# A change to a kernel

A Trainium2 kernel in Tile. Each change is traced through the code before it is run; then its result is given, and at the end why.

## The inputs

From the reference program:

~~~python
D_MODEL = 1024
BATCH = 1
SEQ = 512
DEPTH = 1
D_MIX = D_MODEL
D_NSA = D_MIX // 2
D_CONV = D_MIX - D_NSA
HEAD_DIM = 64
N_HEADS = D_NSA // HEAD_DIM
N_KV = 2
REP = N_HEADS // N_KV
KV_W = N_KV * HEAD_DIM
N_GATES = 3 * N_HEADS
D_IN = D_NSA + 6 * KV_W + N_GATES + 3 * D_CONV
L_CMP = 32
S_CMP = 16
L_SLC = 64
N_SEL = 16
WINDOW = 512
Q_BLOCK = 128
CMP_HIDDEN = 256
CONV_W = 3
D_FF = 2816
N_BUCKETS = 32
MAX_DIST = 128
RMS_EPS = 1e-6
NEG = -1e30
FORCE_BONUS = 1e4
kernel_name = "hybrid_nsa_shortconv_convffn_block"
_drawn_inputs = setup_inputs
def setup_inputs(seed: int = 0) -> dict:
    key = jax.random.key(seed)
    ks = jax.random.split(key, 20)
    def nrm(k, shape, scale):
        return jax.random.normal(k, shape, jnp.float32) * scale
    return {
        'x': nrm(ks[0], (BATCH, SEQ, D_MODEL), 1.0),
        'norm_mix_pre': 1.0 + nrm(ks[1], (DEPTH, D_MODEL), 0.05),
        'norm_mix_post': 1.0 + nrm(ks[2], (DEPTH, D_MODEL), 0.05),
        'norm_ffn_pre': 1.0 + nrm(ks[3], (DEPTH, D_MODEL), 0.05),
        'norm_ffn_post': 1.0 + nrm(ks[4], (DEPTH, D_MODEL), 0.05),
        'w_in': nrm(ks[5], (DEPTH, D_MODEL, D_IN), D_MODEL ** -0.5),
        'pe_cmp_k': nrm(ks[6], (DEPTH, L_CMP, HEAD_DIM), 0.5),
        'pe_cmp_v': nrm(ks[7], (DEPTH, L_CMP, HEAD_DIM), 0.5),
        'w_cmp_k1': nrm(ks[8], (DEPTH, L_CMP * HEAD_DIM, CMP_HIDDEN), (L_CMP * HEAD_DIM) ** -0.5),
        'w_cmp_k2': nrm(ks[9], (DEPTH, CMP_HIDDEN, HEAD_DIM), CMP_HIDDEN ** -0.5),
        'w_cmp_v1': nrm(ks[10], (DEPTH, L_CMP * HEAD_DIM, CMP_HIDDEN), (L_CMP * HEAD_DIM) ** -0.5),
        'w_cmp_v2': nrm(ks[11], (DEPTH, CMP_HIDDEN, HEAD_DIM), CMP_HIDDEN ** -0.5),
        'rel_bias': nrm(ks[12], (N_HEADS, N_BUCKETS), 0.5),
        'conv_mix_w': nrm(ks[13], (DEPTH, CONV_W, D_CONV), CONV_W ** -0.5),
        'w_out': nrm(ks[14], (DEPTH, D_MIX, D_MODEL), D_MIX ** -0.5),
        'w_ffn_up': nrm(ks[15], (DEPTH, D_MODEL, 2 * D_FF), D_MODEL ** -0.5),
        'ffn_conv_w': nrm(ks[16], (DEPTH, CONV_W, 2 * D_FF), CONV_W ** -0.5),
        'w_ffn_down': nrm(ks[17], (DEPTH, D_FF, D_MODEL), D_FF ** -0.5),
    }
def setup_inputs(seed=0):
    import zlib
    import numpy as np
    out = dict(_drawn_inputs(seed))
    spreads = {}
    factors = {'pe_cmp_k': 3.597}
    for name, (base, spread) in spreads.items():
        noise = np.random.default_rng([zlib.crc32(name.encode()), seed]).standard_normal(out[name].shape)
        drawn = base * np.exp(spread * noise) if base else spread * noise
        out[name] = jnp.asarray(drawn.astype(out[name].dtype))
    for name, factor in factors.items():
        out[name] = (out[name] * factor).astype(out[name].dtype)
    return out
~~~

## The kernel

This version passes the check below.

~~~python
import math
from contextlib import ExitStack, nullcontext
import numpy as np
import concourse.bass as bass
import concourse.tile as tile
from concourse import mybir
from concourse._compat import with_exitstack
from concourse.masks import make_identity
F32 = mybir.dt.float32
F32R = mybir.dt.float32r
AF = mybir.ActivationFunctionType
ALU = mybir.AluOpType
AX = mybir.AxisListType
S = 512
D = 1024
P = 128
NT = S // P
KT = D // P
HD = 64
NH = 8
NG = 2
NB = 32
NCMP = 31
DFF = 2816
NF = DFF // P
EPS = 1e-6
BIG = 1e30
ORDER = ("c1 q2:4 h0 q2:4 h1 q3:4 h2 q3:4 h3 g0:4 h4 g0:4 h5 x0:4 h6 x0:4 h7 s b0 "
         "g1 x1 b1 g2 x2 b2 g3 x3 b3")
LOADS = "T0 g w T1 T2 w b T3 T4 T5 w T6 T7", "x0 x1 v x2 x3 s0", "s1"
T_TILES = 20
WARM = 8
def f32(ap):
    return ap.bitcast(F32)
class Stream:
    def __init__(self, tc, nc, raw, ring, items, loads=3, splits=2):
        self.tc, self.nc, self.raw, self.ring, self.items = tc, nc, raw, ring, items
        self.loads, self.splits = loads, splits
        self.raws, self.tiles = [], []
        self.at = 0
        self.early = False
        self.pool_lo = set()
        self.pieces = {}
        self.other = {}
    def _load(self):
        n = len(self.raws)
        src, cols, name = self.items[n][:3]
        t = self.raw.tile([P, 1024], F32, tag="raw", name=f"raw_{name}")
        self.nc.sync.dma_start(t[:, :cols], src)
        self.raws.append(t)
    def _split(self):
        n = len(self.tiles)
        _, cols, name = self.items[n][:3]
        pool, tag, bufs = self.other.get(name, (self.ring, "ring", None))
        t = pool.tile([P, 2, 1024], F32R, tag=tag, bufs=bufs, name=f"w_{name}")
        eng = self.nc.gpsimd if name in self.pool_lo else self.nc.vector
        step = self.pieces.get(name, cols)
        for c in range(0, cols, step):
            cs = slice(c, c + step)
            self.nc.scalar.activation(t[:, 0, cs], self.raws[n][:, cs], AF.Copy)
            eng.tensor_tensor(t[:, 1, cs], self.raws[n][:, cs], f32(t[:, 0, cs]), op=ALU.subtract)
        self.tiles.append(t)
    def ahead(self, splits, loads):
        last = len(self.items)
        while len(self.tiles) < min(self.at + splits, last):
            while len(self.raws) <= len(self.tiles):
                self._load()
            with self.tc.high_priority(30) if self.early else nullcontext():
                self._split()
        while len(self.raws) < min(self.at + loads, last):
            self._load()
    def next(self, ahead=None):
        ahead = self.splits if ahead is None else ahead
        self.ahead(1, 1)
        t = self.tiles[self.at]
        self.at += 1
        self.ahead(ahead, ahead + self.loads)
        return t
@with_exitstack
def block_kernel(ctx: ExitStack, tc: tile.TileContext, a, out):
    nc = tc.nc
    MM = nc.tensor.matmul
    act = nc.scalar.activation
    const = ctx.enter_context(tc.tile_pool(name="const", bufs=1))
    rawp = ctx.enter_context(tc.tile_pool(name="rawp", bufs=3))
    ringp = ctx.enter_context(tc.tile_pool(name="ringp", bufs=4))
    hpool = ctx.enter_context(tc.tile_pool(name="hpool", bufs=1))
    ps = ctx.enter_context(tc.tile_pool(name="ps", bufs=1, space=bass.MemoryType.PSUM))
    dram = ctx.enter_context(tc.tile_pool(name="dram", bufs=1, space=bass.MemoryType.DRAM))
    def bank(tag, bufs, name):
        return ps.tile([P, 512], F32, tag=tag, bufs=bufs, name=name)
    mm_bank = lambda name: bank("mm", 3, name)
    sc_bank = lambda name: bank("sc", 2, name)
    pt_bank = lambda name: bank("pt", 2, name)
    o_bank = lambda name: bank("o", 1, name)
    def split(hi, lo, src):
        act(hi, src, AF.Copy)
        nc.vector.tensor_tensor(lo, src, f32(hi), op=ALU.subtract)
    VK = [0, 2, 5, KT]
    items = [(a["w_v"][:, 280 * VK[n]:280 * VK[n + 1]], 280 * (VK[n + 1] - VK[n]), f"v{n}") for n in range(3)]
    wt = lambda n, name: (a["w_t"][n].rearrange("p k c -> p (k c)"), 1024, name)
    c1 = lambda c: (a["w_c1"][c].rearrange("p l c -> p (l c)"), 1024, f"c1_{c}")
    items += [wt(2, "k0"), wt(3, "k1"), wt(0, "c0"), wt(4, "q0"), wt(5, "q1"), wt(1, "c1")]
    named = {"q2": wt(6, "q2"), "q3": wt(7, "q3")}
    named.update({f"h{c}": c1(c) for c in range(8)})
    named.update({f"{n}{c}": wt(8 + 3 * c + k, f"t{n}{c}") for c in range(4) for k, n in enumerate("gxb")})
    steps = {"s": 1, "q2": 8, "q3": 8, "c1": 8}
    steps.update({f"h{c}": 2 for c in range(8)})
    steps.update({f"{n}{c}": 8 for c in range(4) for n in "gxb"})
    order = []
    for what in ORDER.split():
        name, _, count = what.partition(":")
        order.append((name, int(count) if count else steps[name]))
    assert {n for n, _ in order} == set(steps) and all(sum(c for n, c in order if n == k) == v for k, v in steps.items())
    done_by = lambda names: max(sum(c for _, c in order[:n + 1]) for n, (k, _) in enumerate(order) if k in names)
    PRE1, PRE2, TOTAL = done_by(["q2", "q3", "c1"]), done_by(["s"]), sum(steps.values())
    seen = {"c1"}
    for name, _ in order:
        if name not in seen and name in named:
            items.append(named[name])
            seen.add(name)
    OK = [4, 5, 6, 7, 0, 1, 2, 3]
    items += [(a["w_o"][k * P:(k + 1) * P, :], 1024, f"o{k}") for k in OK]
    UP = [m + h * NF for m in range(NF) for h in range(2)]
    items += [(a["w_u"][m].rearrange("p k c -> p (k c)"), 1024, f"u{m}") for m in UP]
    items += [(a["w_d"][f * P:(f + 1) * P, :], 1024, f"d{f}") for f in range(NF)]
    W = Stream(tc, nc, rawp, ringp, items)
    W.pieces["v0"] = 280
    W.pool_lo |= {f"c1_{c}" for c in range(8)}
    def mm3(dst, wh, wl, xh, xl, first, last):
        MM(dst, wh, xh, start=first, stop=False)
        MM(dst, wh, xl, start=False, stop=False)
        MM(dst, wl, xh, start=False, stop=last)
    opool_cm = tc.tile_pool(name="opool", bufs=2)
    opool = opool_cm.__enter__()
    ph1_cm = tc.tile_pool(name="ph1", bufs=1)
    ph1 = ph1_cm.__enter__()
    def r16(name, dt=F32):
        return ph1.tile([P, 4096], dt, tag="r16", bufs=3, name=name)
    def t2(name):
        return ph1.tile([P, 520], F32, tag="t2", bufs=3, name=name)
    startup = tc.manual_schedule()
    startup.__enter__()
    first = const.tile([P, 1], F32, name="first")
    nc.vector.memset(first, 0.0)
    act(first, first, AF.Exp)
    gT = const.tile([P, KT], F32, name="gT")
    xT = r16("xT").rearrange("p (k s) -> p k s", k=KT)
    xt = r16("xt").rearrange("p (t d) -> p t d", t=NT)
    oh = t2("oh")
    relT = const.tile([NB, NH], F32, name="relT")
    zero = ph1.tile([P, S], F32R, tag="pth", bufs=2, name="zero")
    nc.vector.memset(f32(zero), 0.0)
    wu = mm_bank("wu")
    for n in range(WARM):
        MM(wu, zero[:, :P], zero, start=n == 0, stop=n == WARM - 1)
    vec = t2("vec")
    vbig = ph1.tile([NH, P], F32, tag="gz", bufs=1, name="vbig")
    nc.gpsimd.memset(vbig, BIG)
    vd = dram.tile([NH, 640], F32, name="vd")
    vrows = [dram.tile([P, 4 * 640], F32, name=f"vrows{n}") for n in range(2)]
    def load(what):
        if what == "w":
            W.ahead(0, len(W.raws) + 1)
        elif what == "g":
            nc.sync.dma_start(gT, a["g_mix_pre"])
        elif what == "b":
            nc.sync.dma_start(oh[:NB, :S], a["onehot"])
            nc.sync.dma_start(relT, a["relT"])
        elif what == "v":
            nc.sync.dma_start(vd[:, :S], vec[:NH, :S])
            nc.sync.dma_start(vd[:, S:], vbig)
        elif what[0] == "s":
            n = int(what[1])
            nc.sync.dma_start(vrows[n], bass.AP(tensor=vd.tensor, offset=vd.offset + n * 4 * 640,
                                                ap=[[0, P], [1, 4 * 640]]))
        elif what[0] == "T":
            k = int(what[1])
            nc.sync.dma_start(xT[:, k, :], a["xT"][k * P:(k + 1) * P, :])
        else:
            t = int(what[1])
            nc.sync.dma_start(xt[:, t, :], a["x"][t * P:(t + 1) * P, :])
    for what in LOADS[0].split():
        load(what)
    mhalf = const.tile([P, 1], F32, name="mhalf")
    nc.gpsimd.memset(mhalf, -0.5)
    ident = const.tile([P, P], F32, name="ident")
    make_identity(nc, ident)
    zc = [ph1.tile([P, NH, 32], F32, name=f"zc{n}") for n in range(2)]
    bd = ph1.tile([P, 2, 4, P], F32R, name="bd")
    for z in zc:
        nc.gpsimd.memset(z, 0.0)
    nc.gpsimd.memset(f32(bd), 0.0)
    G = const.tile([P, NT, 24], F32, name="G")
    KC = const.tile([P, 2, NG, 32], F32R, name="KC")
    VC = const.tile([P, NG, 2, HD], F32R, name="VC")
    def rstd_of(ss, name):
        r = const.tile([P, 1], F32, tag="rstd", bufs=4, name=name)
        nc.gpsimd.tensor_scalar(r, ss[:, 0:1], ss[:, 1:2], EPS, op0=ALU.add, op1=ALU.add)
        nc.gpsimd.tensor_tensor(r, r, mhalf, op=ALU.pow)
        return r
    def stat(name):
        return const.tile([P, 2], F32, tag="stat", bufs=8, name=name)
    hT = hpool.tile([P, 2, KT, S], F32R, name="hT", tag="hT")
    def transposed(dst, t, src, name):
        for q in range(2):
            tr = pt_bank(f"tr_{name}_{t}_{q}")
            for k in range(4):
                nc.tensor.transpose(tr[:, k * P:(k + 1) * P],
                                    src[:, (4 * q + k) * P:(4 * q + k + 1) * P], ident)
            ks, tok = slice(4 * q, 4 * q + 4), slice(t * P, (t + 1) * P)
            split(dst[:, 0, ks, tok], dst[:, 1, ks, tok], tr.rearrange("p (k c) -> p k c", k=4))
    V2 = ph1.tile([P, NT, 2, NG, 2, HD], F32R, name="V2")
    R = const.tile([P, 2, NT], F32, name="R")
    Rb = ph1.tile([P, S], F32, name="Rb")
    ones = ph1.tile([P, P], F32, tag="ptl", bufs=2, name="ones")
    nc.gpsimd.memset(ones, 1.0)
    pvs = [o_bank("pv0"), sc_bank("pv1"), sc_bank("pv2"), pt_bank("pv3")]
    wv = []
    for k in range(KT):
        act(hT[:, 0, k, :], xT[:, k, :], AF.Copy, scale=gT[:, k:k + 1])
        nc.vector.scalar_tensor_tensor(hT[:, 1, k, :], xT[:, k, :], gT[:, k:k + 1], f32(hT[:, 0, k, :]),
                                       op0=ALU.mult, op1=ALU.subtract)
        if k == 1:
            pb = mm_bank("pb")
            MM(pb[:NH, :], relT, oh[:NB, :S], start=True, stop=True)
        if k == 3:
            act(vec[:NH, :S], pb[:NH, :], AF.Copy, scale=-1.0)
            for what in LOADS[1].split():
                load(what)
        if k == 6:
            W.ahead(1, 1)
        if k in VK:
            wv.append(W.next(0))
        w, kk = wv[-1], k - VK[len(wv) - 1]
        mv = w[:, :, kk * 280:kk * 280 + 280]
        for t in range(NT):
            pv, tok = pvs[t][:, :280], slice(t * P, (t + 1) * P)
            MM(pv, hT[:, 0, k, tok], mv[:, 0], start=k == 0, stop=False)
            MM(pv, hT[:, 1, k, tok], mv[:, 0], start=False, stop=False)
            MM(pv, hT[:, 0, k, tok], mv[:, 1], start=False, stop=k == KT - 1)
    dgs = ph1.tile([P, S], F32, tag="pth", bufs=2, name="dgs")
    for what in LOADS[2].split():
        load(what)
    def square1(t):
        ss = stat(f"ss_{t}")
        act(xt[:, t, :], xt[:, t, :], AF.Square, scale=1.0 / 32.0, accum_out=ss[:, 0:1])
        nc.gpsimd.tensor_scalar(ss[:, 0:1], ss[:, 0:1], 1.0, EPS, op0=ALU.mult, op1=ALU.add)
        nc.gpsimd.tensor_tensor(R[:, 0, t:t + 1], ss[:, 0:1], mhalf, op=ALU.pow)
        nc.vector.tensor_scalar(dgs[:, t * P:(t + 1) * P], ident, R[:, 0, t:t + 1], None, op0=ALU.mult)
    def proj_steps(p, w, k0=0, k1=KT):
        for k in range(k0, k1):
            c = slice(k * P, (k + 1) * P)
            mm3(p, w[:, 0, c], w[:, 1, c], hT[:, 0, k, :], hT[:, 1, k, :], k == 0, k == KT - 1)
            yield
    def proj(name, ahead=None):
        p = mm_bank(f"pp_{name}")
        for _ in proj_steps(p, W.next(ahead)):
            pass
        return p
    W.ahead(2, 3)
    for t in range(NT):
        square1(t)
    W.ahead(3, 3)
    pk = [proj("k0", 0), proj("k1", 0)]
    pc0 = pt_bank("pp_c0")
    wq = W.next(0)
    W.ahead(1, 2)
    for _ in proj_steps(pc0, wq, 0, 3):
        pass
    prb = mm_bank("prb")
    MM(prb, ones, dgs, start=True, stop=True)
    act(Rb, prb, AF.Copy)
    for _ in proj_steps(pc0, wq, 3, KT):
        pass
    nc.vector.tensor_scalar(R[:, 1], R[:, 0], -1.0, None, op0=ALU.mult)
    U = r16("U").rearrange("p (h u) -> p h u", h=NH)
    for n, v in enumerate(vrows):
        nc.sync.dma_start(U[:, 4 * n:4 * n + 4, :], bass.AP(tensor=v.tensor, offset=v.offset + P - 1,
                                                            ap=[[4 * 640 - 1, P], [640, 4], [1, S]]))
    def v_out(t):
        pv = pvs[t]
        r = R[:, 0, t:t + 1]
        src = pv[:, :256].rearrange("p (b d) -> p b d", d=HD)
        v2 = V2[:, t].rearrange("p b g s d -> p (b g) s d")
        act(v2[:, :, 0, :], src, AF.Copy, scale=r)
        nc.vector.scalar_tensor_tensor(v2[:, :, 1, :], src, r, f32(v2[:, :, 0, :]), op0=ALU.mult, op1=ALU.subtract)
        e = const.tile([P, 24], F32, tag="ge", bufs=2, name=f"ge_{t}")
        act(e, pv[:, 256:280], AF.Exp, scale=R[:, 1, t:t + 1])
        nc.vector.tensor_scalar(e, e, 1.0, None, op0=ALU.add)
        nc.vector.reciprocal(G[:, t, :], e)
    startup.__exit__(None, None, None)
    convw = const.tile([P, 4, 3], F32, name="convw")
    ffnw = const.tile([P, 2 * NF, 3], F32, name="ffnw")
    peT = const.tile([P, 2, 16], F32, name="peT")
    nc.sync.dma_start(peT, a["pe"])
    nc.sync.dma_start(convw, a["conv_w"])
    nc.sync.dma_start(ffnw, a["ffn_w"])
    rmask = const.tile([P, 1], F32, name="rmask")
    nc.gpsimd.memset(rmask, 1.0)
    nc.gpsimd.memset(rmask[:NCMP], 0.0)
    def normed(p, name):
        t = t2(name)[:, :S]
        nc.vector.tensor_tensor(t, p, Rb, op=ALU.mult)
        return t
    KK = r16("KK", F32R).rearrange("p (g s j b c) -> p g s j b c", g=NG, s=2, j=NT, b=2)
    for b in range(2):
        t = normed(pk[b], f"kt{b}")
        for g in range(NG):
            own = slice(g * HD, (g + 1) * HD)
            oth = slice((1 - g) * HD, (2 - g) * HD)
            src = t[own, :].rearrange("p (j c) -> p j c", j=NT)
            split(KK[own, g, 0, :, b, :], KK[own, g, 1, :, b, :], src)
            nc.sync.dma_start(f32(KK[oth, g, :, :, b, :]), f32(KK[own, g, :, :, b, :]))
    for t in range(NT):
        v_out(t)
    Q2 = r16("Q2", F32R).rearrange("p (h t) -> p h t", h=NH)
    def queries(qa, p):
        p = normed(p, f"qt{qa}")
        for e in range(2):
            own = slice(e * HD, (e + 1) * HD)
            oth = slice((1 - e) * HD, (2 - e) * HD)
            h = 2 * qa + e
            act(Q2[own, h, :], p[own, :], AF.Copy, scale=-0.125)
            nc.vector.scalar_tensor_tensor(Q2[oth, h, :], p[own, :], -0.125, f32(Q2[own, h, :]),
                                           op0=ALU.mult, op1=ALU.subtract)
    X = opool.tile([P, 16, 2, 2, NG, 32], F32R, tag="o16", name="X")
    nc.vector.memset(f32(X[:, :, :, :, :, NCMP:]), 0.0)
    def blocks(kv, p):
        p = normed(p, f"ct{kv}")
        for lh in range(2):
            x32 = ph1.tile([P, 8, NG, 32], F32, tag="t2", bufs=3, name=f"x32_{kv}_{lh}")
            for lp in range(2):
                for g in range(NG):
                    src = p[g * HD:(g + 1) * HD, :]
                    v = bass.AP(tensor=src.tensor, offset=src.offset + lp + 16 * lh,
                                ap=[src.ap[0], [2, 8], [16, NCMP]])
                    pev = peT[lp * HD:(lp + 1) * HD, kv, lh * 8:lh * 8 + 8]
                    nc.vector.tensor_tensor(
                        x32[lp * HD:(lp + 1) * HD, :, g, :NCMP], v,
                        pev[:, :, None].to_broadcast([HD, 8, NCMP]), op=ALU.add)
            ls = slice(lh * 8, lh * 8 + 8)
            split(X[:, ls, kv, 0, :, :NCMP], X[:, ls, kv, 1, :, :NCMP], x32[:, :, :, :NCMP])
    blocks(0, pc0)
    for qa in range(2):
        queries(qa, proj(f"q{qa}"))
    phs = {}
    def hidden_steps(c):
        if c == 0:
            phs[0] = mm_bank("ph")
        w = W.next()
        for l in range(2):
            l2 = 2 * c + l
            for kv in range(2):
                xs = X[:, l2, kv].rearrange("p s g n -> p (s g n)")
                for s in range(2):
                    cc = slice(l * 512 + kv * 256, l * 512 + kv * 256 + 256)
                    MM(phs[0][:, kv * 256:kv * 256 + 256], xs, w[:, s, cc],
                       start=l2 == 0 and kv == 0 and s == 0, stop=l2 == 15 and kv == 1 and s == 1)
            yield
    def second_layer():
        w2 = ph1.tile([P, 2, 2, HD], F32, tag="gz", bufs=1, name="w2")
        nc.sync.dma_start(w2, a["w_c2"])
        ph = phs[0]
        g1 = t2("g1")
        act(g1[:HD, :S], ph[HD:, :], AF.Copy)
        nc.vector.tensor_tensor(g1[:HD, :S], ph[:HD, :], g1[:HD, :S], op=ALU.add)
        act(g1[:HD, :S], g1[:HD, :S], AF.Gelu_apprx_tanh)
        pg = pt_bank("pg")
        for n in range(4):
            nc.tensor.transpose(pg[:, n * HD:(n + 1) * HD], g1[:HD, n * P:(n + 1) * P], ident[:HD, :HD])
        GT = ph1.tile([P, 2, HD], F32, tag="t2", bufs=3, name="GT")
        GV = ph1.tile([P, 2, NG, 4, 32], F32, tag="t2", bufs=3, name="GV")
        pgv = pg[:, :256].rearrange("p (v f c) -> p v f c", v=2, f=2)
        nc.vector.tensor_copy(GT, pgv[:, 0])
        for g in range(NG):
            nc.vector.tensor_copy(GV[:, :, g], pgv[:, 1, :, None, 32 * g:32 * g + 32].to_broadcast([P, 2, 4, 32]))
        pc = pt_bank("pc")
        for hf in range(2):
            MM(pc[:HD, :HD], w2[:, hf, 0, :], GT[:, hf, :], start=hf == 0, stop=hf == 1)
        split(KC[:HD, 0], KC[:HD, 1], pc[:HD, :HD].rearrange("p (g n) -> p g n", g=NG))
        nc.sync.dma_start(f32(KC[HD:]), f32(KC[:HD]))
        for g in range(NG):
            pvc = pt_bank(f"pvc{g}")
            for hf in range(2):
                MM(pvc[:, :HD], GV[:, hf, g].rearrange("p r n -> p (r n)"), w2[:, hf, 1, :],
                   start=hf == 0, stop=hf == 1)
            split(VC[:, g, 0, :], VC[:, g, 1, :], pvc[:, :HD])
    def c1_steps():
        p = mm_bank("pp_c1")
        yield from proj_steps(p, W.next())
        blocks(1, p)
    def q_steps(qa):
        p = mm_bank(f"pp_q{qa}")
        yield from proj_steps(p, W.next())
        queries(qa, p)
    def s_steps():
        second_layer()
        yield
    oTc = opool.tile([P, 2, 4, S], F32R, tag="o16", name="oTc")
    oTn = opool.tile([P, 2, 4, S], F32R, tag="o16", name="oTn")
    cz, ct = {}, {}
    def g_steps(c):
        p = mm_bank(f"pcg{c}")
        yield from proj_steps(p, W.next())
        z = cz[c] = t2(f"cz{c}")
        nc.vector.tensor_tensor(z[:, 2:S + 2], p, Rb, op=ALU.mult)
        nc.gpsimd.memset(z[:, :2], 0.0)
    def x_steps(c):
        p = mm_bank(f"pxt{c}")
        yield from proj_steps(p, W.next())
        z = cz[c]
        nc.vector.tensor_tensor(z[:, 2:S + 2], p, z[:, 2:S + 2], op=ALU.mult)
        nc.gpsimd.tensor_tensor(z[:, 2:S + 2], z[:, 2:S + 2], Rb, op=ALU.mult)
        t = ct[c] = t2(f"ct{c}")[:, :S]
        nc.gpsimd.tensor_scalar(t, z[:, 2:S + 2], convw[:, c, 2:3], 1.0, op0=ALU.mult, op1=ALU.mult)
        for tap in (1, 0):
            nc.vector.scalar_tensor_tensor(t, z[:, tap:S + tap], convw[:, c, tap:tap + 1], t,
                                           op0=ALU.mult, op1=ALU.add)
        nc.gpsimd.tensor_tensor(t, t, Rb, op=ALU.mult)
    def b_steps(c):
        p = mm_bank(f"pbg{c}")
        yield from proj_steps(p, W.next())
        nc.vector.tensor_tensor(ct[c], p, ct[c], op=ALU.mult)
        split(oTc[:, 0, c, :], oTc[:, 1, c, :], ct[c])
    kinds = {"q": q_steps, "h": hidden_steps, "g": g_steps, "x": x_steps, "b": b_steps}
    def work():
        live = {}
        for name, count in order:
            if name not in live:
                live[name] = (c1_steps() if name == "c1" else s_steps() if name == "s"
                              else kinds[name[0]](int(name[1:])))
            left[name] = left.get(name, steps[name]) - count
            for _ in range(count):
                next(live[name])
                yield
            if not left[name]:
                next(live[name], None)
    left = {}
    filler = work()
    def fill(n):
        for _ in range(n):
            next(filler, None)
    zs, pcs = {}, {}
    def compressed_scores(i):
        pcs[i] = sc_bank(f"pcs{i}")
        pcv = pcs[i].rearrange("p (h s n) -> p h s n", h=NH, s=2)
        for h in range(NH):
            MM(pcv[:, h], Q2[:, h, i * P:(i + 1) * P], KC[:, :, h // 4, :],
               start=True, stop=True)
    def compressed_softmax(i):
        nv = 8 * i + 7
        z = zs[i] = zc[i % 2]
        if i < 2:
            nc.gpsimd.memset(z[:, :, nv:], 0.0)
        pcv = pcs[i].rearrange("p (h s n) -> p h s n", h=NH, s=2)
        zv = z[:, :, :nv]
        u0 = 384 - P * i + 31
        uv = U[:, :, u0:u0 + 16 * (nv - 1) + 1:16]
        nc.vector.tensor_tensor(zv, pcv[:, :, 0, :nv], uv, op=ALU.add)
        nc.vector.tensor_tensor(zv, pcv[:, :, 1, :nv], zv, op=ALU.add)
        m = const.tile([P, NH], F32, tag="cm", bufs=2, name=f"cm{i}")
        nc.vector.tensor_reduce(m, zv, axis=AX.X, op=ALU.min)
        nc.vector.tensor_tensor(zv, zv, m[:, :, None].to_broadcast([P, NH, nv]), op=ALU.subtract)
        act(zv, zv, AF.Exp, scale=-1.0)
        sm = const.tile([P, NH], F32, tag="csm", bufs=2, name=f"csm{i}")
        nc.vector.tensor_reduce(sm, zv, axis=AX.X, op=ALU.add)
        nc.vector.reciprocal(sm, sm)
        gv = G[:, i, :].rearrange("p (h b) -> p h b", b=3)[:, :, 0]
        nc.vector.tensor_tensor(sm, sm, gv, op=ALU.mult)
        if i == 0:
            nc.vector.tensor_scalar(sm, sm, rmask, None, op0=ALU.mult)
        nc.vector.tensor_tensor(zv, zv, sm[:, :, None].to_broadcast([P, NH, nv]), op=ALU.mult)
    class Part:
        def __init__(self, i, g, bs):
            self.i, self.g, self.bs, self.n = i, g, bs, f"{i}{g}{bs[0]}"
            self.p, self.nk = {}, P * (i + 1)
            nb = len(bs)
            self.sums = const.tile([P, 4, nb], F32, tag=f"sums{nb}", bufs=2, name=f"sums{self.n}")
            self.mins = const.tile([P, 4, nb], F32, tag=f"mins{nb}", bufs=2, name=f"mins{self.n}")
        def score(self, r):
            i, g, nk = self.i, self.g, self.nk
            h = 4 * g + r
            q = Q2[:, h, i * P:(i + 1) * P]
            sc = sc_bank(f"sc{self.n}{r}")
            p = self.p[r] = ph1.tile([P, S], F32, tag="P", bufs=8, name=f"P{self.n}{r}")
            n = nk * len(self.bs)
            for s in range(2):
                k = KK[:, g, s, :i + 1, self.bs[0], :] if i else KK[:, g, s, 0].rearrange("p b c -> p (b c)")
                MM(sc[:, :n], q, k, start=s == 0, stop=s == 1)
            for b in range(len(self.bs)):
                v = p[:, b * nk:(b + 1) * nk]
                m = self.mins[:, r, b:b + 1]
                nc.vector.tensor_tensor_reduce(v, sc[:, b * nk:(b + 1) * nk], U[:, h, 384 - P * i:S], 1.0, 3e38,
                                               ALU.add, ALU.min, m)
                act(v, v, AF.Exp, bias=m, scale=-1.0, accum_out=self.sums[:, r, b:b + 1])
        def scale(self, r0=0, r1=4):
            i, g, nk, bs = self.i, self.g, self.nk, self.bs
            sums = self.sums[:, r0:r1]
            nc.vector.reciprocal(sums, sums)
            gv = G[:, i, 12 * g:12 * g + 12].rearrange("p (r b) -> p r b", b=3)
            nc.vector.tensor_tensor(sums, sums, gv[:, r0:r1, 1 + bs[0]:2 + bs[-1]], op=ALU.mult)
            for r in range(r0, r1):
                for b in range(len(bs)):
                    v = self.p[r][:, b * nk:(b + 1) * nk]
                    if r == 0:
                        nc.gpsimd.tensor_scalar(v, v, self.sums[:, r, b:b + 1], 1.0, op0=ALU.mult, op1=ALU.mult)
                    else:
                        act(v, v, AF.Copy, scale=self.sums[:, r, b:b + 1])
        def chunks(self):
            return [(b, j) for b in range(len(self.bs)) for j in range(self.i + 1)]
        def turn(self, b, j):
            tr = pt_bank(f"tr{self.n}{b}{j}")
            c0 = b * self.nk + j * P
            for r in range(4):
                nc.tensor.transpose(tr[:, r * P:(r + 1) * P], self.p[r][:, c0:c0 + P], ident)
            pth = ph1.tile([P, S], F32R, tag="pth", bufs=2, name=f"pth{self.n}{b}{j}")
            ptl = ph1.tile([P, S], F32R, tag="ptl", bufs=2, name=f"ptl{self.n}{b}{j}")
            split(pth, ptl, tr)
            return pth, ptl
        def pv(self, o, b, j, pt, first):
            v = V2[:, j, self.bs[b], self.g].rearrange("p s d -> p (s d)")
            MM(o, v, pt[0], start=first, stop=False)
            MM(o, v, pt[1], start=False, stop=False)
    def compressed_turn(i, g):
        tr = pt_bank(f"trc{i}{g}")
        nc.tensor.transpose(tr[:, :P], zs[i][:, 4 * g:4 * g + 4, :].rearrange("p r n -> p (r n)"), ident)
        if i == 0:
            for r in range(4):
                rows = slice(32 * r, 32 * r + 32)
                split(bd[rows, 0, r, :], bd[rows, 1, r, :], tr[rows, :P])
            return
        zt = ph1.tile([P, 2, P], F32R, tag="gz", bufs=1, name=f"zt{i}{g}")
        split(zt[:, 0, :], zt[:, 1, :], tr[:, :P])
        for r in range(4):
            rows = slice(32 * r, 32 * r + 32)
            nc.sync.dma_start(f32(bd[rows, :, r, :]), f32(zt[rows]))
    def compressed_pv(o, g):
        vc = VC[:, g].rearrange("p s d -> p (s d)")
        for s in range(2):
            MM(o, vc, bd[:, s].rearrange("p r c -> p (r c)"), start=False, stop=s == 1)
    def finish(o, i, g):
        tok = slice(i * P, (i + 1) * P)
        t = t2(f"olo{i}{g}")
        act(t[:HD, :S], o[HD:, :], AF.Copy)
        ov = o[:HD, :].rearrange("p (k e c) -> p k e c", e=2, c=P)
        tv = t[:HD, :S].rearrange("p (k e c) -> p k e c", e=2, c=P)
        f = ph1.tile([P, 2, P], F32, tag="gz", bufs=1, name=f"fin{i}{g}")
        for e in range(2):
            nc.vector.tensor_tensor(f[e * HD:(e + 1) * HD], ov[:, :, e, :], tv[:, :, e, :], op=ALU.add)
        split(oTn[:, 0, 2 * g:2 * g + 2, tok], oTn[:, 1, 2 * g:2 * g + 2, tok], f)
    parts = []
    for i in range(NT - 1, -1, -1):
        for g in range(NG):
            parts += [(i, g, (0, 1))] if i == 0 else [(i, g, (0,)), (i, g, (1,))]
    nsteps = len(parts)
    W.early = True
    cur = Part(*parts[0])
    for r in range(4):
        cur.score(r)
        if r % 2:
            cur.scale(r - 1, r + 1)
    o = None
    done = 0
    for n, (i, g, bs) in enumerate(parts):
        nxt = Part(*parts[n + 1]) if n + 1 < nsteps else None
        first, last = bs[0] == 0, bs[-1] == 1
        if n < 2:
            want = (PRE1, PRE2)[n]
        else:
            want = PRE2 + int((TOTAL - PRE2) * ((n - 1) / (nsteps - 2)) ** 1.3)
        inner = int((want - done) * 0.6) if n != 1 else 0
        fill(want - done - inner)
        done = want
        if n == 1:
            compressed_scores(i)
            compressed_softmax(i)
        if first:
            o = o_bank(f"o{i}{g}")
        if last and g == 1 and i:
            compressed_scores(i - 1)
            compressed_softmax(i - 1)
        todo = cur.chunks()
        pend = None
        for m in range(max(4, len(todo))):
            share = inner * (m + 1) // 4 - inner * m // 4 if m < 4 else 0
            if nxt and m < 4:
                nxt.score(m)
                fill(share // 2)
                share -= share // 2
                if m % 2:
                    nxt.scale(m - 1, m + 1)
            pt = None
            if m < len(todo):
                pt = cur.turn(*todo[m])
                if m == 0 and (first if n > 1 else last):
                    compressed_turn(i, g)
            fill(share)
            if pend:
                cur.pv(o, *pend, first and pend[:2] == todo[0])
            pend = (*todo[m], pt) if pt else None
        if pend:
            cur.pv(o, *pend, first and pend[:2] == todo[0])
        if last:
            compressed_pv(o, g)
            finish(o, i, g)
        cur = nxt
    fill(1000)
    ph1_cm.__exit__(None, None, None)
    late = ctx.enter_context(tc.tile_pool(name="late", bufs=1, reuse_waits="tile", side="right"))
    x1 = late.tile([P, NT, D], F32, name="x1")
    h2T = hpool.tile([P, 2, KT, S], F32R, tag="hT", name="h2T")
    LAST_O, LAST = 5, 3
    def token_major(w_tiles, ys, acts, on_half, on_tile, order):
        for t in range(NT):
            for hf in range(2):
                for w, k in zip(w_tiles, order):
                    one(ys[t, hf], acts, w, k, t, hf, False, k == order[-1])
                on_half(t, hf)
            on_tile(t)
    def one(y, acts, w, k, t, hf, first, last):
        oh_, ol_ = acts(k, t)
        cs = slice(hf * 512, (hf + 1) * 512)
        MM(y, oh_, w[:, 0, cs], start=first, stop=False)
        MM(y, ol_, w[:, 0, cs], start=False, stop=False)
        MM(y, oh_, w[:, 1, cs], start=False, stop=last)
    with tc.tile_pool(name="ph2", bufs=1, reuse_waits="tile") as ph2:
        g1t = ph2.tile([P, D], F32, name="g1t")
        g2t = ph2.tile([P, D], F32, name="g2t")
        nc.sync.dma_start(g1t, a["g_mix_post"].broadcast_to([P, D]))
        nc.sync.dma_start(g2t, a["g_ffn_pre"].broadcast_to([P, D]))
        nc.sync.dma_start(x1, a["x"].rearrange("(t p) d -> p t d", p=P))
        for k in OK[-LAST_O:]:
            W.other[f"o{k}"] = (ph2, "wl", LAST_O)
        def oacts(k, t):
            o_ = oTn if k < 4 else oTc
            tok = slice(t * P, (t + 1) * P)
            return o_[:, 0, k % 4, tok], o_[:, 1, k % 4, tok]
        banks = {(0, 0): pt_bank, (0, 1): pt_bank, (1, 0): mm_bank, (1, 1): mm_bank,
                 (2, 0): mm_bank, (2, 1): o_bank, (3, 0): sc_bank, (3, 1): sc_bank}
        sweep = [(1, 0), (1, 1), (2, 0), (3, 0), (3, 1), (0, 0), (0, 1), (2, 1)]
        ys = {th: banks[th](f"y{th[0]}{th[1]}") for th in sweep}
        for n, k in enumerate(OK[:-LAST_O]):
            w = W.next()
            for th in sweep:
                one(ys[th], oacts, w, k, *th, n == 0, False)
        ssq, tts = {}, {}
        def half_done(t, hf):
            if hf == 0:
                ssq[t] = stat(f"ssy{t}")
                tts[t] = ph2.tile([P, D], F32, tag="tt", bufs=3, name=f"tt{t}")
            cs = slice(hf * 512, (hf + 1) * 512)
            junk = ph2.tile([P, S], F32, tag="junk", bufs=2, name=f"jk{t}{hf}")
            act(junk, ys[t, hf], AF.Square, scale=1.0 / 32.0, accum_out=ssq[t][:, hf:hf + 1])
            nc.vector.tensor_tensor(tts[t][:, cs], ys[t, hf], g1t[:, cs], op=ALU.mult)
            if hf == 0 and t >= 2:
                transposed(h2T, t - 2, tts[t - 2], "h2")
        def tile_done(t):
            r = rstd_of(ssq[t], f"rsy{t}")
            s2 = stat(f"ss2_{t}")
            for hf in range(2):
                cs = slice(hf * 512, (hf + 1) * 512)
                nc.vector.scalar_tensor_tensor(x1[:, t, cs], tts[t][:, cs], r, x1[:, t, cs],
                                               op0=ALU.mult, op1=ALU.add)
                act(tts[t][:, cs], x1[:, t, cs], AF.Square, scale=1.0 / 32.0, accum_out=s2[:, hf:hf + 1])
            r = rstd_of(s2, f"rs2_{t}")
            nc.vector.scalar_tensor_tensor(tts[t], x1[:, t, :], r, g2t, op0=ALU.mult, op1=ALU.mult)
        W.ahead(LAST_O + 2, LAST_O + 3)
        wl = [W.next(2) for _ in range(LAST_O)]
        token_major(wl, ys, oacts, half_done, tile_done, OK[-LAST_O:])
        def up_mm(pu, w, cols):
            for k in range(KT):
                c = slice(k * P, (k + 1) * P)
                mm3(pu[:, cols], w[:, 0, c], w[:, 1, c], h2T[:, 0, k, cols], h2T[:, 1, k, cols],
                    k == 0, k == KT - 1)
        early = []
        W.ahead(3, 6)
        for n in range(4):
            w = W.next(max(3 - n, 1))
            pu = (mm_bank if n < 3 else o_bank)(f"pu{n}")
            up_mm(pu, w, slice(0, 256))
            early.append((w, pu))
            if n in (1, 2):
                transposed(h2T, n + 1, tts[n + 1], "h2")
        for w, pu in early:
            up_mm(pu, w, slice(256, 512))
    opool_cm.__exit__(None, None, None)
    ph3 = ctx.enter_context(tc.tile_pool(name="ph3", bufs=1, reuse_waits="tile"))
    aT = ph3.tile([P, NF, 2, S], F32R, name="aT")
    def cv(name):
        return ph3.tile([P, S], F32, tag="cv", bufs=6, name=name)
    def up_conv(m, pu):
        t = cv(f"cv{m}")
        act(t, pu, AF.Copy, scale=ffnw[:, m, 2:3])
        nc.vector.scalar_tensor_tensor(t[:, 1:], pu[:, :S - 1], ffnw[:, m, 1:2], t[:, 1:], op0=ALU.mult, op1=ALU.add)
        nc.vector.scalar_tensor_tensor(t[:, 2:], pu[:, :S - 2], ffnw[:, m, 0:1], t[:, 2:], op0=ALU.mult, op1=ALU.add)
        return t
    ts = {}
    for n, m in enumerate(UP):
        if n < len(early):
            pu = early[n][1]
        else:
            w = W.next()
            pu = mm_bank(f"pu{n}")
            up_mm(pu, w, slice(0, S))
        ts[m] = up_conv(m, pu)
        if m >= NF:
            f = m - NF
            tg, tu = ts[f], ts[m]
            act(tg, tg, AF.Gelu_apprx_tanh)
            nc.vector.tensor_tensor(tg, tg, tu, op=ALU.mult)
            split(aT[:, f, 0, :], aT[:, f, 1, :], tg)
    def dacts(f, t):
        tok = slice(t * P, (t + 1) * P)
        return aT[:, f, 0, tok], aT[:, f, 1, tok]
    banks = {(0, 0): pt_bank, (0, 1): pt_bank, (1, 0): o_bank, (1, 1): sc_bank,
             (2, 0): sc_bank, (2, 1): mm_bank, (3, 0): mm_bank, (3, 1): mm_bank}
    ys = {th: banks[th](f"z{th[0]}{th[1]}") for th in banks}
    for f in range(NF - LAST):
        w = W.next()
        for th in banks:
            one(ys[th], dacts, w, f, *th, f == 0, False)
    gpo = ph3.tile([P, D], F32, name="gpo")
    nc.sync.dma_start(gpo, a["g_ffn_post"].broadcast_to([P, D]))
    fin = {}
    def half_done(t, hf):
        if hf == 0:
            fin[t] = stat(f"ssz{t}")
        junk, tt = cv(f"jz{t}{hf}"), cv(f"tz{t}{hf}")
        act(junk, ys[t, hf], AF.Square, scale=1.0 / 32.0, accum_out=fin[t][:, hf:hf + 1])
        nc.vector.tensor_tensor(tt, ys[t, hf], gpo[:, hf * 512:(hf + 1) * 512], op=ALU.mult)
        fin[t, hf] = tt
    def tile_done(t):
        r = rstd_of(fin[t], f"rsz{t}")
        for hf in range(2):
            cs = slice(hf * 512, (hf + 1) * 512)
            nc.vector.scalar_tensor_tensor(fin[t, hf], fin[t, hf], r, x1[:, t, cs], op0=ALU.mult, op1=ALU.add)
            nc.sync.dma_start(out[t * P:(t + 1) * P, cs], fin[t, hf])
    wl = [W.next(1) for _ in range(LAST)]
    token_major(wl, ys, dacts, half_done, tile_done, list(range(NF - LAST, NF)))
def _bucket_onehot():
    d = np.arange(S)
    df = np.maximum(d, 1).astype(np.float32)
    large = 16 + (np.log(df / np.float32(16)) / np.float32(math.log(8.0)) * np.float32(16)).astype(np.int32)
    bucket = np.where(d < 16, d, np.minimum(large, NB - 1))
    m = np.zeros((NB, S), np.float32)
    m[bucket, S - 1 - d] = 1.0
    return m
def _layout(i):
    w = i["w_in"][0]
    def cols(c0, n=P):
        return w[:, c0:c0 + n].reshape(KT, P, n).transpose(1, 0, 2)
    order = [512, 640, 768, 1024] + [P * q for q in range(4)]
    for c in range(4):
        order += [1816 + P * c, 2328 + P * c, 1304 + P * c]
    w_v = np.concatenate([cols(896), cols(1152, 152)], axis=2).reshape(P, KT * 280)
    c1 = np.stack([i["w_cmp_k1"][0].reshape(16, P, 256), i["w_cmp_v1"][0].reshape(16, P, 256)], axis=2)
    c2 = np.stack([i["w_cmp_k2"][0].reshape(2, P, HD), i["w_cmp_v2"][0].reshape(2, P, HD)], axis=2)
    pe = np.stack([i["pe_cmp_k"][0].reshape(16, P).T, i["pe_cmp_v"][0].reshape(16, P).T], axis=1)
    arrays = {
        "x": i["x"][0],
        "xT": i["x"][0].T,
        "g_mix_pre": i["norm_mix_pre"][0].reshape(KT, P).T, "g_mix_post": i["norm_mix_post"],
        "g_ffn_pre": i["norm_ffn_pre"], "g_ffn_post": i["norm_ffn_post"],
        "w_t": np.stack([cols(c) for c in order]),
        "w_v": w_v,
        "w_c1": c1.reshape(8, 2, P, 512).transpose(0, 2, 1, 3),
        "w_c2": c2.transpose(1, 0, 2, 3),
        "pe": pe,
        "relT": i["rel_bias"].T,
        "onehot": _bucket_onehot(),
        "conv_w": i["conv_mix_w"][0].reshape(3, 4, P).transpose(2, 1, 0),
        "ffn_w": i["ffn_conv_w"][0].reshape(3, 2 * NF, P).transpose(2, 1, 0),
        "w_o": i["w_out"][0],
        "w_u": i["w_ffn_up"][0].reshape(KT, P, 2 * NF, P).transpose(2, 1, 0, 3),
        "w_d": i["w_ffn_down"][0],
    }
    return {k: np.ascontiguousarray(v) for k, v in arrays.items()}
def kernel(**inputs):
    import concourse.bacc as bacc
    from concourse.bass_utils import run_bass_kernel_spmd
    arrays = _layout({k: np.asarray(v) for k, v in inputs.items()})
    nc = bacc.Bacc("TRN2", target_bir_lowering=False, num_devices=1)
    a = {k: nc.dram_tensor(f"in_{k}", v.shape, mybir.dt.from_np(v.dtype), kind="ExternalInput").ap()
         for k, v in arrays.items()}
    out = nc.dram_tensor("out_0", (S, D), F32, kind="ExternalOutput").ap()
    with tile.TileContext(nc) as tc:
        block_kernel(tc, a, out)
    r = run_bass_kernel_spmd(nc, [{f"in_{k}": v for k, v in arrays.items()}], core_ids=[0])
    return r.results[0]["out_0"].reshape(1, S, D)
~~~

## The check

Each version is built for the chip and then run in the instruction-level simulator with its race detector on. The run must end, and the outputs must be finite and agree with the reference within bounds. A version can fail by a data race, a semaphore race, a deadlock, NaN or inf, wrong values, a read of memory that it has not written, or a refusal by the build. The simulator fills memory that was never written with NaN and refuses most reads of bytes that still belong to an earlier tile. Tile gives a tile its slot at its first write; tiles of one tag take their slots in the order in which the code first writes them, while other ready work may be reordered; a deadlock over slots is found when the kernel is built.

## Change 1, to the kernel above

~~~diff
--- before.py
+++ after.py
@@ -23,6 +23,8 @@
 NCMP = 31
 DFF = 2816
 NF = DFF // P
+NJ = NF // 2
+DJ = [list(range(j, min(j + 2, NJ))) for j in range(0, NJ, 2)]
 EPS = 1e-6
 BIG = 1e30
 ORDER = ("c1 q2:4 h0 q2:4 h1 q3:4 h2 q3:4 h3 g0:4 h4 g0:4 h5 x0:4 h6 x0:4 h7 s b0 "
@@ -42,17 +44,28 @@
         self.pool_lo = set()
         self.pieces = {}
         self.other = {}
+        self.made = {}
+        self.cap = 10000
     def _load(self):
         n = len(self.raws)
         src, cols, name = self.items[n][:3]
         t = self.raw.tile([P, 1024], F32, tag="raw", name=f"raw_{name}")
-        self.nc.sync.dma_start(t[:, :cols], src)
+        if isinstance(src, list):
+            for at, part in src:
+                self.nc.sync.dma_start(t[:, at:at + 512], part)
+        else:
+            self.nc.sync.dma_start(t[:, :cols], src)
         self.raws.append(t)
     def _split(self):
         n = len(self.tiles)
         _, cols, name = self.items[n][:3]
         pool, tag, bufs = self.other.get(name, (self.ring, "ring", None))
         t = pool.tile([P, 2, 1024], F32R, tag=tag, bufs=bufs, name=f"w_{name}")
+        if name in self.made:
+            for cs, src in self.made[name](self.raws[n], t):
+                self.part(t, cs, src)
+            self.tiles.append(t)
+            return
         eng = self.nc.gpsimd if name in self.pool_lo else self.nc.vector
         step = self.pieces.get(name, cols)
         for c in range(0, cols, step):
@@ -60,8 +73,11 @@
             self.nc.scalar.activation(t[:, 0, cs], self.raws[n][:, cs], AF.Copy)
             eng.tensor_tensor(t[:, 1, cs], self.raws[n][:, cs], f32(t[:, 0, cs]), op=ALU.subtract)
         self.tiles.append(t)
+    def part(self, t, cs, src):
+        self.nc.scalar.activation(t[:, 0, cs], src, AF.Copy)
+        self.nc.vector.tensor_tensor(t[:, 1, cs], src, f32(t[:, 0, cs]), op=ALU.subtract)
     def ahead(self, splits, loads):
-        last = len(self.items)
+        last = min(len(self.items), self.cap)
         while len(self.tiles) < min(self.at + splits, last):
             while len(self.raws) <= len(self.tiles):
                 self._load()
@@ -123,7 +139,11 @@
     items += [(a["w_o"][k * P:(k + 1) * P, :], 1024, f"o{k}") for k in OK]
     UP = [m + h * NF for m in range(NF) for h in range(2)]
     items += [(a["w_u"][m].rearrange("p k c -> p (k c)"), 1024, f"u{m}") for m in UP]
-    items += [(a["w_d"][f * P:(f + 1) * P, :], 1024, f"d{f}") for f in range(NF)]
+    wd = lambda f, n: a["w_d"][f * P:(f + 1) * P, n * 512:(n + 1) * 512]
+    items += [(a["w_d"][2 * j * P:(2 * j + 1) * P, :], 1024, f"da{j}") for j in range(NJ)]
+    items += [([(0, wd(2 * j + 1, 1)), (512, wd(2 * j, 1))], 1024, f"db{j}") for j in range(NJ)]
+    items += [([(0, wd(2 * j + 1, 0))], 1024, f"dc{j}") for j in range(NJ)]
+    items += [([(512 * n, wd(2 * j + 1, 1)) for n, j in enumerate(js)], 512 * len(js), f"dd{js[0]}") for js in DJ]
     W = Stream(tc, nc, rawp, ringp, items)
     W.pieces["v0"] = 280
     W.pool_lo |= {f"c1_{c}" for c in range(8)}
@@ -686,7 +706,35 @@
             up_mm(pu, w, slice(256, 512))
     opool_cm.__exit__(None, None, None)
     ph3 = ctx.enter_context(tc.tile_pool(name="ph3", bufs=1, reuse_waits="tile"))
-    aT = ph3.tile([P, NF, 2, S], F32R, name="aT")
+    sb = ph3.tile([P, NJ, 2, 256], F32, name="sb")
+    sc_ = ph3.tile([P, NJ, 2, 256], F32, name="sc")
+    def acts_tile(name):
+        return ph3.tile([P, 2, 2, 256], F32R, tag="ah", bufs=NJ, name=name)
+    ah = {}
+    lo_, hi_ = slice(0, 512), slice(512, 1024)
+    tres, late_t1 = [], []
+    def made_a(j):
+        def f(raw, t):
+            if not tres:
+                late_t1.append((j, raw, t))
+                return [(lo_, raw[:, lo_])]
+            nc.gpsimd.tensor_tensor(tres[j], raw[:, hi_], raw[:, lo_], op=ALU.subtract)
+            return (lo_, raw[:, lo_]), (hi_, tres[j])
+        return f
+    def made_b(j):
+        def f(raw, t):
+            nc.gpsimd.tensor_tensor(raw[:, hi_], raw[:, lo_], raw[:, hi_], op=ALU.subtract)
+            nc.gpsimd.tensor_tensor(tres[j], raw[:, lo_], tres[j], op=ALU.subtract)
+            return (lo_, raw[:, hi_]), (hi_, tres[j])
+        return f
+    def made_c(j):
+        def f(raw, t):
+            nc.gpsimd.tensor_tensor(tres[j], raw[:, lo_], tres[j], op=ALU.subtract)
+            return (lo_, raw[:, lo_]), (hi_, tres[j])
+        return f
+    for j in range(NJ):
+        W.made[f"da{j}"], W.made[f"db{j}"], W.made[f"dc{j}"] = made_a(j), made_b(j), made_c(j)
+    W.cap = next(n for n, x in enumerate(W.items) if x[2] == "da0") + 3
     def cv(name):
         return ph3.tile([P, S], F32, tag="cv", bufs=6, name=name)
     def up_conv(m, pu):
@@ -708,27 +756,89 @@
             f = m - NF
             tg, tu = ts[f], ts[m]
             act(tg, tg, AF.Gelu_apprx_tanh)
-            nc.vector.tensor_tensor(tg, tg, tu, op=ALU.mult)
-            split(aT[:, f, 0, :], aT[:, f, 1, :], tg)
-    def dacts(f, t):
-        tok = slice(t * P, (t + 1) * P)
-        return aT[:, f, 0, tok], aT[:, f, 1, tok]
-    banks = {(0, 0): pt_bank, (0, 1): pt_bank, (1, 0): o_bank, (1, 1): sc_bank,
-             (2, 0): sc_bank, (2, 1): mm_bank, (3, 0): mm_bank, (3, 1): mm_bank}
-    ys = {th: banks[th](f"z{th[0]}{th[1]}") for th in banks}
-    for f in range(NF - LAST):
-        w = W.next()
-        for th in banks:
-            one(ys[th], dacts, w, f, *th, f == 0, False)
+            jj = f // 2
+            if f % 2 == 0:
+                nc.vector.tensor_tensor(tg, tg, tu, op=ALU.mult)
+                even = tg.rearrange("p (m c) -> p m c", m=2)
+                nc.gpsimd.tensor_tensor(sb[:, jj, 0], even[:, 0], even[:, 1], op=ALU.subtract)
+            else:
+                odd = sc_[:, jj]
+                nc.vector.tensor_tensor(odd.rearrange("p m c -> p (m c)"), tg, tu, op=ALU.mult)
+                nc.gpsimd.tensor_tensor(even[:, 1], even[:, 1], odd[:, 1], op=ALU.add)
+                nc.gpsimd.tensor_tensor(sb[:, jj, 1], even[:, 1], even[:, 0], op=ALU.subtract)
+                t = ah["a", jj] = acts_tile(f"aa{jj}")
+                split(t[:, 0], t[:, 1], even)
+    W.cap = 10000
+    whole = hpool.tile([P, 16, 512], F32, tag="hT", name="tres")
+    tres += [whole[:, j] for j in range(NJ)]
+    spare = [whole[:, 12 + n] for n in range(4)]
+    for j, raw, t in late_t1:
+        nc.gpsimd.tensor_tensor(tres[j], raw[:, hi_], raw[:, lo_], op=ALU.subtract)
+        W.part(t, hi_, tres[j])
+    def acts_ready(ph, j):
+        if ph == "a" or (ph, j) in ah:
+            return
+        t = ah[ph, j] = acts_tile(f"a{ph}{j}")
+        if ph == "d":
+            js = DJ[j]
+            n = slice(0, len(js))
+            split(t[:, 0, n], t[:, 1, n], sb[:, js[0]:js[-1] + 1, 1])
+        else:
+            src = sb if ph == "b" else sc_
+            split(t[:, 0], t[:, 1], src[:, j])
+            if ph == "b":
+                nc.gpsimd.tensor_tensor(sb[:, j, 1], sc_[:, j, 0], sb[:, j, 1], op=ALU.subtract)
+    bx = [pt_bank(f"zx{m}") for m in range(2)]
+    by = [sc_bank(f"zy{m}") for m in range(2)]
+    bw = [mm_bank(f"zw{m}") for m in range(2)]
+    bz = [mm_bank("zz0"), o_bank("zz1")]
+    def prod(bk, m, t, x, n, first, last):
+        cs = slice(n * 512, (n + 1) * 512)
+        tok = slice(m * P, (m + 1) * P)
+        MM(bk[m], x[:, 0, n, tok], t[:, 0, cs], start=first, stop=False, skip_group_check=True)
+        MM(bk[m], x[:, 1, n, tok], t[:, 0, cs], start=False, stop=False, skip_group_check=True)
+        MM(bk[m], x[:, 0, n, tok], t[:, 1, cs], start=False, stop=last, skip_group_check=True)
+    def phase(ph, banks, opens, skew):
+        tiles = []
+        def second(j):
+            for m in range(2):
+                prod(banks[1], m, tiles[j], ah[ph, j], 1, opens[1] and j == 0, j == NJ - 1)
+        for j in range(NJ):
+            w = W.next()
+            acts_ready(ph, j)
+            tiles.append(w)
+            for m in range(2):
+                prod(banks[0], m, w, ah[ph, j], 0, opens[0] and j == 0, j == NJ - 1)
+            if j == skew:
+                for i in range(skew):
+                    second(i)
+            if j >= skew:
+                second(j)
+            nxt = {"a": "b", "b": "c", "c": "d"}[ph]
+            if j + 1 < NJ:
+                acts_ready(ph, j + 1)
+            elif ph != "c":
+                acts_ready(nxt, 0)
     gpo = ph3.tile([P, D], F32, name="gpo")
     nc.sync.dma_start(gpo, a["g_ffn_post"].broadcast_to([P, D]))
+    phase("a", (bx, by), (True, True), 2)
+    c1, c57, c2 = [], [], []
+    for m in range(2):
+        c1.append(spare[m])
+        act(c1[m], bx[m], AF.Copy)
+    for m in range(2):
+        c57.append(spare[2 + m])
+        act(c57[m], by[m], AF.Copy)
+    phase("b", (bw, bx), (True, False), 1)
     fin = {}
-    def half_done(t, hf):
-        if hf == 0:
+    def half_done(t, hf, y, other):
+        if t not in fin:
             fin[t] = stat(f"ssz{t}")
-        junk, tt = cv(f"jz{t}{hf}"), cv(f"tz{t}{hf}")
-        act(junk, ys[t, hf], AF.Square, scale=1.0 / 32.0, accum_out=fin[t][:, hf:hf + 1])
-        nc.vector.tensor_tensor(tt, ys[t, hf], gpo[:, hf * 512:(hf + 1) * 512], op=ALU.mult)
+        cs = slice(hf * 512, (hf + 1) * 512)
+        tt, junk = cv(f"tz{t}{hf}"), cv(f"jz{t}{hf}")
+        nc.vector.tensor_tensor(tt, y, other, op=ALU.add)
+        act(junk, tt, AF.Square, scale=1.0 / 32.0, accum_out=fin[t][:, hf:hf + 1])
+        nc.vector.tensor_tensor(tt, tt, gpo[:, cs], op=ALU.mult)
         fin[t, hf] = tt
     def tile_done(t):
         r = rstd_of(fin[t], f"rsz{t}")
@@ -736,8 +846,47 @@
             cs = slice(hf * 512, (hf + 1) * 512)
             nc.vector.scalar_tensor_tensor(fin[t, hf], fin[t, hf], r, x1[:, t, cs], op0=ALU.mult, op1=ALU.add)
             nc.sync.dma_start(out[t * P:(t + 1) * P, cs], fin[t, hf])
-    wl = [W.next(1) for _ in range(LAST)]
-    token_major(wl, ys, dacts, half_done, tile_done, list(range(NF - LAST, NF)))
+    for m in range(2):
+        nc.vector.tensor_tensor(c57[m], bw[m], c57[m], op=ALU.add)
+    for m in range(2):
+        c2.append(cv(f"c2{m}"))
+        act(c2[m], bx[m], AF.Copy)
+        nc.vector.tensor_tensor(c57[m], bx[m], c57[m], op=ALU.add)
+    phase("c", (bz, bw), (True, False), 1)
+    tail = len(DJ) - 2
+    tiles = []
+    for n, js in enumerate(DJ):
+        w = W.next(2)
+        tiles.append(w)
+        acts_ready("d", n)
+        if n + 1 < len(DJ):
+            acts_ready("d", n + 1)
+        if n < tail:
+            for m in range(2):
+                for i in range(len(js)):
+                    prod(by, m, w, ah["d", n], i, False, False)
+        if n == 0:
+            for m in range(2):
+                t = 2 + m
+                fin[t] = stat(f"ssz{t}")
+                half_done(t, 0, bw[m], c2[m])
+        if n == 1:
+            for m in range(2):
+                t = 2 + m
+                tt, junk = cv(f"tz{t}1"), cv(f"jz{t}1")
+                act(junk, c57[m], AF.Square, scale=1.0 / 32.0, accum_out=fin[t][:, 1:2])
+                nc.vector.tensor_tensor(tt, c57[m], gpo[:, 512:], op=ALU.mult)
+                fin[t, 1] = tt
+                tile_done(t)
+        if n == 2:
+            for m in range(2):
+                half_done(m, 0, bz[m], c1[m])
+    for m in range(2):
+        for n in range(tail, len(DJ)):
+            for i in range(len(DJ[n])):
+                prod(by, m, tiles[n], ah["d", n], i, False, n == len(DJ) - 1 and i == len(DJ[n]) - 1)
+        half_done(m, 1, by[m], c2[m])
+        tile_done(m)
 def _bucket_onehot():
     d = np.arange(S)
     df = np.maximum(d, 1).astype(np.float32)
~~~

### Trace

1. The hunks, in order.
- `NJ = 11`; `DJ` = [0,1],[2,3],[4,5],[6,7],[8,9],[10].
- `Stream` gains `made`, `cap`, list sources and `part`.
- The w_d items become da0..10, db0..10, dc0..10 and dd0,2,..,10.
- `aT` gives way to `sb`, `sc_` and tag `ah` (bufs 11). The `made_*` functions and `W.cap` are new.
- The up loop forms sums and differences. `whole` takes tag `hT`.
- Eight banks `bx, by, bw, bz` serve three phases and a tail; `half_done` and the output code change.

2. Is the algebra the same product? Let A11, A21 be even f for tokens 0-255 and 256-511, and A12, A22 odd f. B11, B12 are even rows and B21, B22 odd rows.
- The up loop gives `sb[...,0]` = A11-A21 = S3, `even[:,1]` = A21+A22 = S1, and `sb[...,1]` = S1-A11 = S2. "aa" holds (A11, S1).
- made_a gives B11 and T1 = B12-B11.
- made_b has raw = [B22|B12], so raw hi = B22-B12 = T3 and tres = B22-T1 = T2. The tile is [T3|T2].
- made_c gives B21 and B21-T2 = -T4.
- dd gives B22.

3. Products.
- Phase a: bx = A11·B11 = P1, by = S1·T1 = P5.
- Phase b: bw = S3·T3 = P7, bx += S2·T2 = P6.
- Phase c: bz = A12·B21 = P2, bw += A22·(-T4).
- Tail: by += S4·B22, with `sb[:, j, 1]` = A12-S2 = S4.
- Outputs: bz+c1 = P2+P1 = C11. by+c2 = P5+P3+(P1+P6) = C12. bw+c2 = P7-P4+P1+P6 = C21. c57 = P5+P7+P1+P6 = C22.

These are Winograd's forms with right signs. Tiles 2+m receive C21 and C22, tiles m receive C11 and C12.

4. Overwritten sources. S1 overwrites A21 in `even[:,1]` after `sb[:, jj, 0]` read it. `split(t[:,0], t[:,1], even)` comes last. S4 overwrites S2 only after the "b" split of `sb[:, j]`. tres[j] goes T1, T2, -T4, each after the previous `part` that reads it in code order, so Tile's tracked WAR edges hold it. In made_b, raw hi is replaced before tres is formed, but tres uses raw lo. No stale value.

5. The cap and late T1. At u43, `next()` sets at = index(da0), then `ahead(2, 5)` under cap = index(da0)+3 splits da0, da1 and loads da0..da2. tres is empty, so only lo is split and `late_t1` has two entries. The three raws fill the three slots, no fourth load is issued until cap is lifted, and raw hi of da0, da1 survives. The late loop forms T1 and fills the hi halves before any product. da2 and later see a filled tres.

6. Bytes read without a write? dc loads only columns 0-511 and made_c reads only `raw[:, lo_]`. dd10 has cols = 512, and n = 5 multiplies only i = 0. The "d" tile for n = 5 is written and read only at index 0. `whole[:, 11]` is never read. Spares 12..15 are written by `act` before use. Both columns of every ssz stat are filled before `rstd_of`.

7. Space. `aT` was 22·4096 = 90112 bytes. sb and sc_ are 22528 each and ah is 11·4096 = 45056, together 90112. `whole` is 16·2048 = 32768, equal to h2T. Growth is zero. `whole` replaces h2T at its first write, after the last `up_mm` in code, and no later line reads h2T.

8. Ring, bufs 4, with `skew` = 2: can it deadlock? Phase a, j = 0 splits da2; j = 1 splits da3, so da0..da3 are held. j = 2 calls `next()`, whose split of da4 needs da0's slot, while `second(0)` is emitted later. Does second(0) depend on da4? It reads da0 (hi from the late loop), aa0 and bank by. TensorE work before it is the j = 2 product on da2, also independent of da4. The raw load of da7 waits on da4's split, and nothing in second(0) waits on that load. A wait, no cycle. From j = 3 `second(j)` is immediate; j = 10 closes with stop. With skew 1, j = 1 of b holds db0..db2 and db3 takes da10's slot.

9. Tag `ah`, 11 slots. All eleven "a" tiles live at once. "b0" is made at the end of phase a, after a0's last read; b_{j+1} follows a completed phase. c and d proceed alike, so every awaited release has its readers already emitted.

10. Tag `cv`, 6 slots. In the up loop even, its partner and the odd pair make four. At the end c20, c21 stay; tz20, jz20, tz30, jz30 make six. The jz slots free, taking tz21 and jz21; `tile_done(2)` frees tz20, tz21; tz31, jz31 follow. At n = 2 tz00, jz00, tz10, jz10 fit again, then tz01 and jz01 reuse the junk slots before `tile_done(0)`. No cycle; ssz uses four of 8 stats.

11. PSUM. pt 2, sc 2, mm 3, o 1 give eight banks, each with one full 512-column group. The Trainium skill (PSUM — Partial Sum Buffer) says a matmul without the first flag adds where the bit is set, and that Vector or Scalar accesses leave bits alone. bx starts at phase a, j = 0, and phase b continues with start False, so P6 adds to P1. by starts in `second(0)` since its own argument j is 0. bw and bz likewise. The reads into c1, c57, c2 lie outside the groups, and where a next matmul reopens the bank it has a tracked WAR edge on the same bank, which also excludes a collision. `skip_group_check=True` accompanies the reopened groups.

12. Legality. All new gpsimd operands (raw, tres, sb, sc_, even) are SBUF, as the Trainium skill (PSUM page) requires. Each Vector op has at most one PSUM input: `bw[m], c57[m]`, `bx[m], c57[m]`, `y, other`. F32R operands are written as F32R by act and DVE. Slices `sb[:, js0:js1+1, 1]` and `t[:, 0, n]` both have shape [P, len, 256].

13. Numerics. Sums of a few like-sized terms are split into hi and lo as before, and three products are kept; error grows by a small factor over fp32-like rounding.

14. Weighing. No step leads to a failure. The riskiest new access is da4's write into da0's ring slot ahead of `second(0)`; it is closed because second(0) needs only da0, aa0 and by. The reopened banks come next, closed by bits set in phase a. The forecast is a pass, with residual doubt on those two.

Verdict before the run: it passes the check (chance of passing: 84 in 100).

### Result

The version passed the check. It also gave the right result on a Trainium2 chip.

## Why change 1 passed

A near version read memory that it had not written, or went out of bounds:

~~~text
RuntimeError: Attempt to read data for sbuf tensor tres_4503 (id: 527) accessed memory that's potentially conflicting with
  - h2T_2409 (line 629, id: 335)
~~~

From that version to this one:

~~~diff
--- before.py
+++ after.py
@@ -46,4 +46,5 @@
         self.other = {}
         self.made = {}
+        self.cap = 10000
     def _load(self):
         n = len(self.raws)
@@ -62,7 +63,6 @@
         t = pool.tile([P, 2, 1024], F32R, tag=tag, bufs=bufs, name=f"w_{name}")
         if name in self.made:
-            for cs, src in self.made[name](self.raws[n]):
-                self.nc.scalar.activation(t[:, 0, cs], src, AF.Copy)
-                self.nc.vector.tensor_tensor(t[:, 1, cs], src, f32(t[:, 0, cs]), op=ALU.subtract)
+            for cs, src in self.made[name](self.raws[n], t):
+                self.part(t, cs, src)
             self.tiles.append(t)
             return
@@ -74,6 +74,9 @@
             eng.tensor_tensor(t[:, 1, cs], self.raws[n][:, cs], f32(t[:, 0, cs]), op=ALU.subtract)
         self.tiles.append(t)
+    def part(self, t, cs, src):
+        self.nc.scalar.activation(t[:, 0, cs], src, AF.Copy)
+        self.nc.vector.tensor_tensor(t[:, 1, cs], src, f32(t[:, 0, cs]), op=ALU.subtract)
     def ahead(self, splits, loads):
-        last = len(self.items)
+        last = min(len(self.items), self.cap)
         while len(self.tiles) < min(self.at + splits, last):
             while len(self.raws) <= len(self.tiles):
@@ -709,4 +712,28 @@
         return ph3.tile([P, 2, 2, 256], F32R, tag="ah", bufs=NJ, name=name)
     ah = {}
+    lo_, hi_ = slice(0, 512), slice(512, 1024)
+    tres, late_t1 = [], []
+    def made_a(j):
+        def f(raw, t):
+            if not tres:
+                late_t1.append((j, raw, t))
+                return [(lo_, raw[:, lo_])]
+            nc.gpsimd.tensor_tensor(tres[j], raw[:, hi_], raw[:, lo_], op=ALU.subtract)
+            return (lo_, raw[:, lo_]), (hi_, tres[j])
+        return f
+    def made_b(j):
+        def f(raw, t):
+            nc.gpsimd.tensor_tensor(raw[:, hi_], raw[:, lo_], raw[:, hi_], op=ALU.subtract)
+            nc.gpsimd.tensor_tensor(tres[j], raw[:, lo_], tres[j], op=ALU.subtract)
+            return (lo_, raw[:, hi_]), (hi_, tres[j])
+        return f
+    def made_c(j):
+        def f(raw, t):
+            nc.gpsimd.tensor_tensor(tres[j], raw[:, lo_], tres[j], op=ALU.subtract)
+            return (lo_, raw[:, lo_]), (hi_, tres[j])
+        return f
+    for j in range(NJ):
+        W.made[f"da{j}"], W.made[f"db{j}"], W.made[f"dc{j}"] = made_a(j), made_b(j), made_c(j)
+    W.cap = next(n for n, x in enumerate(W.items) if x[2] == "da0") + 3
     def cv(name):
         return ph3.tile([P, S], F32, tag="cv", bufs=6, name=name)
@@ -742,25 +769,11 @@
                 t = ah["a", jj] = acts_tile(f"aa{jj}")
                 split(t[:, 0], t[:, 1], even)
-    tres = hpool.tile([P, 16, 512], F32, tag="hT", name="tres")
-    spare = [tres[:, 12 + n] for n in range(4)]
-    lo_, hi_ = slice(0, 512), slice(512, 1024)
-    def made_a(j):
-        def f(raw):
-            nc.gpsimd.tensor_tensor(tres[:, j], raw[:, hi_], raw[:, lo_], op=ALU.subtract)
-            return (lo_, raw[:, lo_]), (hi_, tres[:, j])
-        return f
-    def made_b(j):
-        def f(raw):
-            nc.gpsimd.tensor_tensor(raw[:, hi_], raw[:, lo_], raw[:, hi_], op=ALU.subtract)
-            nc.gpsimd.tensor_tensor(tres[:, j], raw[:, lo_], tres[:, j], op=ALU.subtract)
-            return (lo_, raw[:, hi_]), (hi_, tres[:, j])
-        return f
-    def made_c(j):
-        def f(raw):
-            nc.gpsimd.tensor_tensor(tres[:, j], raw[:, lo_], tres[:, j], op=ALU.subtract)
-            return (lo_, raw[:, lo_]), (hi_, tres[:, j])
-        return f
-    for j in range(NJ):
-        W.made[f"da{j}"], W.made[f"db{j}"], W.made[f"dc{j}"] = made_a(j), made_b(j), made_c(j)
+    W.cap = 10000
+    whole = hpool.tile([P, 16, 512], F32, tag="hT", name="tres")
+    tres += [whole[:, j] for j in range(NJ)]
+    spare = [whole[:, 12 + n] for n in range(4)]
+    for j, raw, t in late_t1:
+        nc.gpsimd.tensor_tensor(tres[j], raw[:, hi_], raw[:, lo_], op=ALU.subtract)
+        W.part(t, hi_, tres[j])
     def acts_ready(ph, j):
         if ph == "a" or (ph, j) in ah:
~~~

Inside the up loop each `W.next()` reaches `ahead(2, 5)`: the call that returns u21 splits da0 and the call that returns u43 splits da1, while `h2T` is still read and `whole` does not exist. This is where the change could most easily have broken.

In the near version `W.made` was filled only after that loop. da0 and da1 therefore took the ordinary split: hi columns B12, and no write to `tres[:, 0]` or `tres[:, 1]`. The first reader of those bytes is then made_b, in `tensor_tensor(tres[:, j], raw[:, lo_], tres[:, j]`. The message shows this kind of read: `tres_4503` read where the bytes still belong to `h2T_2409`. It does not name the index, so j = 0 is the likely one.

Here `W.made` is filled before the loop. With `tres` empty, `made_a` splits only `lo_` and records `late_t1`. After `whole` exists, `for j, raw, t in late_t1` writes `tres[0]` and `tres[1]` and fills both hi halves before any product.

The cap of da0 + 3 limits the loads to da0, da1 and da2, which fit the three raw slots, and the late loop still finds both raws.

The deciding rule comes from the check and the message: for most reads, every byte must be written under its own tile before it is read.

The trace in hindsight. The forecast was right. Step 5 decided it: it found two entries in `late_t1`, three raws in three slots, and T1 formed before any product. Step 8's ring order also recounts correctly, though step 14 ranked it as the riskiest access above the place where the near version failed.

Step 14 is false in part: the reopened banks are "closed by bits set in phase a". That holds for bx and by. bw is opened in phase b and reopened in phase c, so its bits are set in phase b. Step 5 is false in its timing: the call that returns u21 already leaves `at` at u43 and splits da0, the raws da0 to da2 are requested before u43, and the call that returns u43 splits only da1. Its counts of two entries and three raws still hold.

The result settles the doubt about the ring order and the reopened groups. The chip run also gave the right sums.

To carry over. When a prefetching stream gets special handling for some items, count which items it has already split or loaded before that handling and its destination tile exist. Then find the line that writes their share before the first read.
